# A change to a kernel

A Trainium2 kernel in Tile for eight cores. Each change is traced through the code before it is run; then its result is given, and at the end why.

## The inputs

From the reference program:

~~~python
D_MODEL = 1024
BATCH = 1
SEQ = 1024
DEPTH = 1
N_META = 16
Q_BLOCK = 128
N_DIFF_HEADS = 4
DIFF_QK_DIM = 64
DIFF_V_DIM = 2 * DIFF_QK_DIM
DIFF_WIDTH = N_DIFF_HEADS * DIFF_V_DIM
N_SB_HEADS = 8
SB_HEAD_DIM = 64
SB_WIDTH = N_SB_HEADS * SB_HEAD_DIM
MIX_WIDTH = DIFF_WIDTH + SB_WIDTH
PROJ_SIZES = (
    N_DIFF_HEADS * 2 * DIFF_QK_DIM,
    N_DIFF_HEADS * 2 * DIFF_QK_DIM,
    N_DIFF_HEADS * DIFF_V_DIM,
    N_SB_HEADS * SB_HEAD_DIM,
    N_SB_HEADS * SB_HEAD_DIM,
    N_SB_HEADS * SB_HEAD_DIM,
)
PROJ_WIDTH = sum(PROJ_SIZES)
D_FF = 2816
CONV_WIDTH = 3
EPS = 1e-6
kernel_name = "hymba_diffattn_stickbreaking_convffn"
_drawn_inputs = setup_float32
def setup_float32(seed: int = 0) -> dict:
    key = jax.random.key(0)
    ks = jax.random.split(key, 16)
    f32 = jnp.float32
    nrm = lambda k, shape, s: jax.random.normal(k, shape, f32) * s
    return {
        "x": nrm(ks[0], (BATCH, SEQ, D_MODEL), 1.0),
        "meta_tokens": nrm(ks[1], (N_META, D_MODEL), 1.0),
        "g_attn": 1.0 + nrm(ks[2], (DEPTH, D_MODEL), 0.02),
        "w_in": nrm(ks[3], (DEPTH, D_MODEL, PROJ_WIDTH), D_MODEL ** -0.5),
        "lam_q1": nrm(ks[4], (DEPTH, DIFF_QK_DIM), 0.1),
        "lam_k1": nrm(ks[5], (DEPTH, DIFF_QK_DIM), 0.1),
        "lam_q2": nrm(ks[6], (DEPTH, DIFF_QK_DIM), 0.1),
        "lam_k2": nrm(ks[7], (DEPTH, DIFF_QK_DIM), 0.1),
        "g_diff": 1.0 + nrm(ks[8], (DEPTH, DIFF_V_DIM), 0.02),
        "g_sb": 1.0 + nrm(ks[9], (DEPTH, SB_HEAD_DIM), 0.02),
        "w_out": nrm(ks[10], (DEPTH, MIX_WIDTH, D_MODEL), MIX_WIDTH ** -0.5),
        "g_ffn": 1.0 + nrm(ks[11], (DEPTH, D_MODEL), 0.02),
        "w_up": nrm(ks[12], (DEPTH, D_MODEL, 2 * D_FF), D_MODEL ** -0.5),
        "conv_w": nrm(ks[13], (DEPTH, CONV_WIDTH, 2 * D_FF), CONV_WIDTH ** -0.5),
        "conv_b": nrm(ks[14], (DEPTH, 2 * D_FF), 0.01),
        "w_down": nrm(ks[15], (DEPTH, D_FF, D_MODEL), D_FF ** -0.5),
        "g_final": 1.0 + nrm(jax.random.fold_in(key, 99), (D_MODEL,), 0.02),
    }
def setup_float32(seed=0):
    import zlib
    import numpy as np
    out = dict(_drawn_inputs(seed))
    spreads = {}
    factors = {'lam_k1': 3.76,
     'lam_q2': 3.955,
     'g_diff': 5.873,
     'g_sb': 4.522,
     'g_ffn': 4.637,
     'conv_b': 8.0,
     'g_final': 2.858}
    for name, (base, spread) in spreads.items():
        noise = np.random.default_rng([zlib.crc32(name.encode()), seed]).standard_normal(out[name].shape)
        drawn = base * np.exp(spread * noise) if base else spread * noise
        out[name] = __import__('jax').numpy.asarray(drawn.astype(out[name].dtype))
    for name, factor in factors.items():
        out[name] = (out[name] * factor).astype(out[name].dtype)
    return out
def setup_inputs():
    return {k: jnp.asarray(v).astype(jnp.bfloat16) for k, v in setup_float32(0).items()}
~~~

## The kernel

This version passes the check below.

~~~python
import math
import numpy as np
import ml_dtypes
from concourse import mybir
import concourse.bass as bass
BF = mybir.dt.bfloat16
F32 = mybir.dt.float32
ALU = mybir.AluOpType
ACT = mybir.ActivationFunctionType
AX = mybir.AxisListType
ENG = mybir.EngineType
P = 128
L = 1040
LP = 1152
NM = 16
D = 1024
KC = D // P
DFF = 2816
NJ = DFF // P
NT = 9
EPS = 1e-6
LAM_INIT = 0.8 - 0.6 * math.exp(-0.3 * 0)
NEG = -1e30
TH = 64
T = TH + 2
CW = 512
CLO = (NM, NM + CW)
NP_ = NJ // 2
def input_shard_spec():
    return {}
def _tables():
    bf = ml_dtypes.bfloat16
    r = np.arange(P)
    mask_s = np.where(r[None, :] > r[:, None], NEG, 0.0)
    mask_t = np.where(r[:, None] > r[None, :], NEG, 0.0)
    mask_ts = np.where(r[:, None] >= r[None, :], NEG, 0.0)
    nincl = np.where(r[:, None] >= r[None, :], -1.0, 0.0)
    w = np.zeros((P, 256))
    w[:, 128] = 1.0
    w[:, 160] = 1.0
    b64 = np.kron(np.eye(2), np.ones((64, 64))) / 64.0
    b128 = np.ones((P, P)) / 128.0
    b1024 = np.ones((P, P)) / 1024.0
    parts = (("mask_ts", mask_ts), ("mask_s", mask_s), ("mask_t", mask_t), ("nincl", nincl), ("w", w),
             ("b64", b64), ("b128", b128), ("b1024", b1024))
    const = np.concatenate([a for _, a in parts], axis=1)
    offs = {}
    o = 0
    for name, a in parts:
        offs[name] = (o, a.shape[1])
        o += a.shape[1]
    t = np.arange(L)
    hi, lo = (t // 8) * 8, t % 8
    alq = np.zeros((8, 4, L))
    alk = np.zeros((8, 4, L))
    sel = np.zeros((8, P, T + 2))
    for c in range(8):
        s = 4.0 ** -(c // 2 + 1)
        alq[c, 0] = 1
        alq[c, 1] = 1
        alq[c, 2] = -s * hi
        alq[c, 3] = -s * lo
        alk[c, 0] = s * hi
        alk[c, 1] = s * lo
        alk[c, 2] = 1
        alk[c, 3] = 1
        for j in range(TH):
            sel[c, j, 2 + j] = 1.0
        for j in range(2):
            sel[c, TH + j, j] = 1.0 if c == 0 else 0.0
            sel[c, TH + 2 + j, j] = 0.0 if c == 0 else 1.0
        sel[c, :, T] = (r // 64 == c % 2)
    ksel = np.zeros((64, LP))
    blk = np.arange(LP) // P
    for rr in range(9):
        ksel[rr] = np.where(rr > blk, -1.0, 0.0)
        ksel[32 + rr] = ksel[rr]
    return ksel.astype(bf), np.eye(P).astype(bf), const.astype(bf), offs, alq.astype(bf), alk.astype(bf), sel.astype(bf)
def kernel(tc, ins, outs):
    nc = tc.nc
    out = outs[0]
    V, S, G, TE, SP = nc.vector, nc.scalar, nc.gpsimd, nc.tensor, nc.sync
    ksel, idt, const, offs, alq, alk, selt = _tables()
    ksel_d = nc.inline_tensor(ksel, name="k_ksel")
    id_d = nc.inline_tensor(idt, name="k_id")
    const_d = nc.inline_tensor(const, name="k_const")
    alq_d = nc.inline_tensor(alq, name="k_alq")
    alk_d = nc.inline_tensor(alk, name="k_alk")
    sel_d = nc.inline_tensor(selt, name="k_sel")
    x = ins["x"].rearrange("o s d -> (o s) d")
    meta = ins["meta_tokens"]
    w_in = ins["w_in"].rearrange("o k n -> (o k) n").rearrange("(c p) n -> p c n", p=P)
    w_up = ins["w_up"].rearrange("o k n -> (o k) n").rearrange("(c p) n -> p c n", p=P)
    w_out = ins["w_out"].rearrange("o k n -> (o k) n").rearrange("(c p) n -> p c n", p=P)
    w_dn = ins["w_down"].rearrange("o k n -> (o k) n").rearrange("(c p) n -> p c n", p=P)
    cp = tc.alloc_tile_pool(name="const", bufs=1)
    mp = tc.alloc_tile_pool(name="main", bufs=1)
    pp = tc.alloc_tile_pool(name="psum", bufs=1, space=bass.MemoryType.PSUM)
    def wtile():
        return pp.tile([P, 512], F32, name="w", tag="w", bufs=5)
    def acctile():
        return pp.tile([P, 512], F32, name="acc", tag="acc", bufs=3)
    ctx = tc.manual_schedule()
    ctx.__enter__()
    idb = cp.tile([P, P], BF, name="idb")
    ident = idb[:]
    cst = cp.tile([P, const.shape[1]], BF, name="cst")
    def C(name):
        o, n = offs[name]
        return cst[:, o:o + n]
    w_off = offs["w"][0]
    ga = cp.tile([8, P], BF, name="ga")
    wv = mp.tile([P, KC, 192], BF, name="wv", tag="wv")
    wqk = mp.tile([P, KC, 256], BF, name="wqk", tag="wqk")
    row = lambda ap: ap.rearrange("o (c p) -> (o c) p", p=P)
    warm = mp.tile([P, 512], BF, name="warm", tag="spA")
    V.memset(warm[:], 0.0)
    apid = nc.scalar.partition_id()
    gpid = nc.gpsimd.partition_id()
    S.dma_start(ga[:], row(ins["g_attn"]))
    S.dma_start(wv[:, :, 64:192], w_in[:, :, bass.ds((apid >> 1) * 128 + 1024, 128)])
    S.dma_start(wv[:, :, 0:64], w_in[:, :, bass.ds(apid * 64 + 2560, 64)])
    S.preload_act_table(ACT.Softplus)
    G.dma_start(wqk[:, :, 0:64], w_in[:, :, bass.ds(gpid * 64, 64)])
    G.dma_start(wqk[:, :, 64:128], w_in[:, :, bass.ds(gpid * 64 + 1536, 64)])
    xa = mp.tile([P, 4, D], BF, name="xa", tag="xa")
    xb = mp.tile([P, 4, D], BF, name="xb", tag="xb")
    x8 = mp.tile([P, D], BF, name="x8", tag="x8")
    xt = [xa[:, i, :] for i in range(4)] + [xb[:, i, :] for i in range(4)] + [x8[:]]
    for i in range(NT):
        if i == 0:
            SP.dma_start(xt[i][0:NM, :], meta[:, :])
            SP.dma_start(xt[i][NM:P, :], x[0:P - NM, :])
        else:
            n = P if i < 8 else NM
            SP.dma_start(xt[i][:n, :], x[P * i - NM:P * i - NM + n, :])
        if i == 0:
            SP.dma_start(idb[:], id_d[:, :])
        if i == 3:
            spid = nc.sync.partition_id()
            SP.dma_start(wqk[:, :, 128:192], w_in[:, :, bass.ds(spid * 64 + 512, 64)])
            SP.dma_start(wqk[:, :, 192:256], w_in[:, :, bass.ds(spid * 64 + 2048, 64)])
    pw = pp.tile([P, 512], F32, name="w", tag="w", bufs=5)
    for i in range(12):
        TE.matmul(pw[:], lhsT=warm[:, 0:P], rhs=warm[:], start=True, stop=True)
    qk4 = mp.tile([P, 4, LP], BF, name="qk4", tag="qk4")
    q_aug, k_aug, q_s, k_st = (qk4[:, i, :] for i in range(4))
    V.memset(q_aug[64:128, :], 0.0)
    V.memset(k_aug[64:128, :], 0.0)
    V.memset(k_aug[96:97, :], 1.0)
    V.memset(q_s[0:64, :], 0.0)
    V.memset(k_aug[0:64, L:], 0.0)
    V.memset(k_st[64:128, L:], 0.0)
    epsc = cp.tile([P, 1], F32, name="epsc")
    V.memset(epsc[:], EPS)
    nhalf = cp.tile([P, 1], F32, name="nhalf")
    V.memset(nhalf[:], -0.5)
    ones = cp.tile([P, P], BF, name="ones")
    V.memset(ones[:], 1.0)
    vec = cp.tile([P, 256], BF, name="vec")
    V.memset(vec[:], 0.0)
    sel = cp.tile([P, T + 2], BF, name="sel")
    emask = cp.tile([P, 1], F32, name="emask")
    lamt = cp.tile([P, 4, 64], BF, name="lamt")
    xo = [cp.tile([P, D], BF, name="xoA"), cp.tile([P, D], BF, name="xoB")]
    SP.dma_start(q_aug[64:68, :L], alq_d[bass.ds(spid, 1), :, :].rearrange("o r l -> (o r) l"))
    SP.dma_start(k_aug[64:68, :L], alk_d[bass.ds(spid, 1), :, :].rearrange("o r l -> (o r) l"))
    SP.dma_start(k_st[0:64, :], ksel_d[:, :])
    SP.dma_start(cst[:], const_d[:, :])
    wo_t = mp.tile([P, KC, D], BF, name="wo_t", tag="wo")
    cw = ins["conv_w"].rearrange("o k n -> (o k) n")
    smalls = [(sel[:], sel_d[bass.ds(spid, 1), :, :].rearrange("o r l -> (o r) l")),
              (vec[8:16, 0:P], row(ins["g_ffn"])),
              (vec[16:17, 0:P], ins["g_diff"][:, :]),
              (vec[17:18, 0:64], ins["g_sb"][:, :]),
              (vec[17:18, 64:128], ins["g_sb"][:, :]),
              (vec[18:62, 0:P], row(ins["conv_b"])),
              (vec[62:106, 0:P], row(cw[0:1, :])),
              (vec[0:44, P:256], row(cw[1:2, :])),
              (vec[44:88, P:256], row(cw[2:3, :])),
              (vec[88:96, P:256], ins["g_final"].rearrange("(c p) -> c p", p=P))]
    for i, nm in enumerate(("lam_q1", "lam_q2", "lam_k1", "lam_k2")):
        smalls.append((lamt[:, i, :], ins[nm][0:1, :].broadcast_to([P, 64])))
    smalls += [(xo[0][0:TH, :], x[bass.ds(spid * TH, TH), :]),
               (xo[0][TH:TH + 2, :], meta[NM - 2:NM, :]),
               (xo[0][TH + 2:TH + 4, :], x[bass.ds(((spid + 15) % 16) * TH + TH - 2, 2), :]),
               (xo[1][0:T, :], x[bass.ds(spid * TH + (CW - 2), T), :])]
    for c in range(0, KC, 2):
        SP.dma_start(wo_t[:, c:c + 2, :], w_out[:, c:c + 2, :])
        for dst, src in smalls[:4]:
            SP.dma_start(dst, src)
        smalls = smalls[4:]
    for dst, src in smalls:
        SP.dma_start(dst, src)
    wu_t = {}
    wd_t = {}
    def load_up(g, view):
        wu_t[g] = view
        for h in range(2):
            for c in range(0, KC, 4):
                SP.dma_start(view[:, c:c + 4, h, :], w_up[:, c:c + 4, h * DFF + g * 256:h * DFF + (g + 1) * 256])
    def load_dn(g, view):
        vs = view if isinstance(view, list) else [view[:, 0, :], view[:, 1, :]]
        wd_t[g] = vs
        for j in range(2):
            SP.dma_start(vs[j], w_dn[:, g * 2 + j, :])
    def up_tile(tag):
        return mp.tile([P, KC, 2, 256], BF, name="wu", tag=tag)[:]
    def dn_tile(tag):
        return mp.tile([P, 2, D], BF, name="wd", tag=tag)[:]
    NE = 6
    for g in range(NE):
        load_up(g, up_tile(f"wu{g}"))
        load_dn(g, dn_tile(f"wd{g}"))
    pg = wtile()
    TE.matmul(pg[:, 0:8], lhsT=ga[:], rhs=idb[0:8, 0:8], start=True, stop=True)
    g_attn = cp.tile([P, 8], F32, name="g_attn")
    V.tensor_copy(g_attn[:], pg[:, 0:8])
    def wv_scale():
        for c in range(KC):
            V.tensor_scalar(wv[:, c, :], wv[:, c, :], g_attn[:, c:c + 1], None, op0=ALU.mult)
    xnT = mp.tile([P, KC, L], BF, name="xnT", tag="xnT")
    vall = mp.tile([P, NT, 258], BF, name="vall", tag="vall")
    V.memset(vall[:, 8, 0:256], 0.0)
    V.memset(vall[:, :, 256:257], 1.0)
    mtok = lambda i: P if i < 8 else NM
    rss = {}
    def norm_t(i):
        n = mtok(i)
        ss = mp.tile([P, 1], F32, name="ss", tag="ss", bufs=9)
        junk = mp.tile([P, D], BF, name="junk", tag="junk", bufs=1)
        S.activation(junk[:n, :], xt[i][:n, :], ACT.Square, accum_out=ss[:n, :])
        rs = mp.tile([P, 1], F32, name="rs", tag="rs", bufs=9)
        ms = mp.tile([P, 1], F32, name="ms", tag="ms", bufs=9)
        G.tensor_scalar(ms[:n, :], ss[:n, :], 1.0 / D, EPS, op0=ALU.mult, op1=ALU.add)
        G.tensor_tensor(rs[:n, :], ms[:n, :], nhalf[:n, 0:1], op=ALU.pow)
        rss[i] = rs
    dgs = {}
    def diag(i):
        n = mtok(i)
        dg = mp.tile([P, P], BF, name="dg", tag="dg", bufs=5)
        V.tensor_scalar(dg[:n, :n], idb[:n, :n], rss[i][:n, :], None, op0=ALU.mult)
        dgs[i] = dg
    def trans(i):
        n = mtok(i)
        dg = dgs[i]
        for h in range(2):
            pt = wtile()
            ptv = pt[:].rearrange("p (c t) -> p c t", c=4)
            for c in range(4):
                cc = h * 4 + c
                TE.matmul(ptv[:, c, :n], lhsT=xt[i][:n, cc * P:(cc + 1) * P], rhs=dg[:n, :n], start=True, stop=True)
            if h == 1 and i % 2 == 1:
                S.activation(xnT[:, h * 4:h * 4 + 4, i * P:i * P + n], ptv[:, :, :n], ACT.Copy)
            else:
                V.tensor_copy(xnT[:, h * 4:h * 4 + 4, i * P:i * P + n], ptv[:, :, :n])
    def vproj(i):
        n = mtok(i)
        pv = wtile()
        for c in range(KC):
            TE.matmul(pv[:n, :192], lhsT=xnT[:, c, i * P:i * P + n], rhs=wv[:, c, :], start=c == 0, stop=c == KC - 1)
        S.activation(vall[:n, i, 64:256], pv[:n, :192], ACT.Copy)
        G.tensor_copy(vall[:n, i, 0:64], vall[:n, i, 64:128])
    def qk_group(lo, hi):
        n = hi - lo
        pq = acctile()
        for c in range(KC):
            TE.matmul(pq[:, :n], lhsT=wqk[:, c, 0:128], rhs=xnT[:, c, lo:hi], start=(c == 0), stop=(c == KC - 1))
        V.tensor_scalar(q_s[64:128, lo:hi], pq[64:128, :n], 0.125, None, op0=ALU.mult)
        V.tensor_scalar(q_aug[0:64, lo:hi], pq[0:64, :n], 0.125, None, op0=ALU.mult)
        pk = acctile()
        for c in range(KC):
            TE.matmul(pk[:, :n], lhsT=wqk[:, c, 128:256], rhs=xnT[:, c, lo:hi], start=(c == 0), stop=(c == KC - 1))
        S.activation(k_st[64:128, lo:hi], pk[64:128, :n], ACT.Copy)
        S.activation(k_aug[0:64, lo:hi], pk[0:64, :n], ACT.Copy)
    def blocks(ch):
        lo = CLO[ch]
        res = []
        for b in range(5 if ch == 0 else 9):
            q0 = max(lo, b * P)
            c0 = q0 - lo
            n = CW - c0
            diag = b * P + P > lo
            m0 = q0 - b * P
            dn = min(P - m0, n) if diag else 0
            res.append((b, c0, n, m0, dn))
        return res
    spA = mp.tile([P, 1408], BF, name="spA", tag="spA")
    spB = mp.tile([P, 3456], BF, name="spB", tag="spB")
    sp_ap = {}
    def z_mm(pz, ch, b, c0, n, m0, dn, stop):
        q0 = CLO[ch] + c0
        TE.matmul(pz[:, :n], lhsT=k_st[:, b * P:(b + 1) * P], rhs=q_s[:, q0:q0 + n], start=True, stop=stop and not dn)
        if dn:
            TE.matmul(pz[:, :dn], lhsT=ident, rhs=C("mask_ts")[:, m0:m0 + dn], start=False, stop=stop)
    def z_ext(pz, stop):
        TE.matmul(pz[:, 16:18], lhsT=k_st[:, 0:P], rhs=q_s[:, 14:16], start=True, stop=False)
        TE.matmul(pz[:, 16:18], lhsT=ident, rhs=C("mask_ts")[:, 14:16], start=False, stop=stop)
    zoff = [0, 0]
    def z_units(ch):
        def unit(b, c0, n, m0, dn):
            buf = (spA, spB)[ch]
            o = zoff[ch]
            pz = wtile()
            z_mm(pz, ch, b, c0, n, m0, dn, True)
            nn = n
            if ch == 0 and b == 4:
                z_ext(pz, True)
                nn = n + 2
            S.activation(buf[:, o:o + nn], pz[:, :nn], ACT.Softplus)
            sp_ap[ch, b] = buf[:, o:o + nn]
            zoff[ch] += nn
        return [lambda a=a: unit(*a) for a in blocks(ch)]
    NMX = {0: 5, 1: 4}
    mpart = [mp.tile([P, 5, 3], F32, name=f"mpart{i}") for i in range(2)]
    negm = [mp.tile([P, 5], BF, name=f"negm{i}") for i in range(2)]
    for ch in range(2):
        V.memset(mpart[ch][:], -3e38)
        V.memset(negm[ch][:], 0.0)
    def max_units(ch):
        def unit(i, q0, qn, kend, pi, k0):
            kn = min(512, kend - k0)
            ps = wtile()
            m0 = max(k0, kend - qn)
            has = m0 < k0 + kn
            TE.matmul(ps[:qn, :kn], lhsT=q_aug[:, q0:q0 + qn], rhs=k_aug[:, k0:k0 + kn], start=True, stop=not has)
            if has:
                TE.matmul(ps[:qn, m0 - k0:kn], lhsT=ident[:, :qn], rhs=C("mask_s")[:, m0 - kend + qn:k0 + kn - kend + qn],
                          start=False, stop=True)
            V.reduce_max(mpart[ch][:qn, i, pi:pi + 1], ps[:qn, :kn], axis=AX.X)
        us = []
        for i in range(NMX[ch]):
            q0 = CLO[ch] + i * P if i < 4 else 0
            qn = P if i < 4 else NM
            kend = q0 + qn
            for pi, k0 in enumerate(range(0, kend, 512)):
                us.append(lambda a=(i, q0, qn, kend, pi, k0): unit(*a))
        us.append(lambda: V.tensor_reduce(negm[ch][:, 0:NMX[ch]], mpart[ch][:, 0:NMX[ch], :], axis=AX.X, op=ALU.max, negate=True))
        return us
    def run(us):
        for u in us:
            u()
    def weave(*lists):
        items = []
        for li, us in enumerate(lists):
            for k, u in enumerate(us):
                items.append(((k + 0.5) / len(us), li, u))
        for _, _, u in sorted(items, key=lambda t: t[:2]):
            u()
    def sched(*lists):
        items = []
        for li, (pos, step, us) in enumerate(lists):
            for k, u in enumerate(us):
                items.append((pos + step * k, li, u))
        for _, _, u in sorted(items, key=lambda t: t[:2]):
            u()
    def max_put(ch):
        lo = CLO[ch]
        pm = wtile()
        for i in range(4):
            TE.matmul(pm[:, i * P:(i + 1) * P], lhsT=negm[ch][:, i:i + 1].broadcast_to([P, P]), rhs=ident, start=True, stop=True)
        (S.copy if ch else V.tensor_copy)(q_aug[96:97, lo:lo + CW], pm[96:97, :])
        if ch == 0:
            pe = wtile()
            TE.matmul(pe[:, 0:NM], lhsT=negm[ch][:, 4:5].broadcast_to([P, P]), rhs=idb[:, 0:NM], start=True, stop=True)
            V.tensor_copy(q_aug[96:97, 0:NM], pe[96:97, 0:NM])
    def h_pass(ch):
        pc = wtile() if ch else acctile()
        bl = blocks(ch)
        for b, c0, n, m0, dn in bl:
            TE.matmul(pc[:, c0:], lhsT=cst[:, w_off + 128 - b:w_off + 256 - b], rhs=sp_ap[ch, b][:, :n],
                      start=b == bl[0][0], stop=b == bl[-1][0])
        hq = q_s[0:64, CLO[ch]:CLO[ch] + CW]
        (S.copy if ch else V.tensor_copy)(hq, pc[0:64, :])
        V.tensor_tensor(hq[32:64, :], pc[32:64, :], hq[32:64, :], op=ALU.subtract)
    slotA = cp.tile([P, 8, 2, T], BF, name="slotA")
    recvA = cp.tile([P, 8, 2, T], BF, name="recvA")
    slotB = [cp.tile([P, 8, T], BF, name=f"slotB{i}") for i in range(2)]
    recvB = [cp.tile([P, 8, T], BF, name=f"recvB{i}") for i in range(2)]
    slot = [[slotA[:, :, 0, :], slotA[:, :, 1, :]], [t[:] for t in slotB]]
    recv = [[recvA[:, :, 0, :], recvA[:, :, 1, :]], [t[:] for t in recvB]]
    def to_slot(ch, ty, writer):
        sl = slot[ch][ty]
        writer(sl[:, :, 2:T], lambda a: a[:, 0:CW].rearrange("p (s t) -> p s t", s=8))
        put_halo(ch, ty)
    def put_halo(ch, ty):
        sl = slot[ch][ty]
        V.tensor_copy(sl[:, 1:8, 0:2], sl[:, 0:7, TH:T])
        if ch == 1:
            V.tensor_copy(sl[:, 0, 0:2], slot[0][ty][:, 7, TH:T])
    LAGA = 2
    def sb_steps(ch):
        bl = blocks(ch)
        st_ = {}
        pbs = {}
        def score(k):
            b, c0, n, m0, dn = bl[k]
            last = b == bl[-1][0]
            ps = wtile()
            z_mm(ps, ch, b, c0, n, m0, dn, False)
            TE.matmul(ps[:, :n], lhsT=C("nincl"), rhs=sp_ap[ch, b][:, :n], start=False, stop=True)
            nn = n
            if ch == 0 and last:
                z_ext(ps, False)
                TE.matmul(ps[:, 16:18], lhsT=C("nincl"), rhs=sp_ap[ch, b][:, 16:18], start=False, stop=True)
                nn = n + 2
            pb = mp.tile([P, 528], BF, name="pb", tag="pb", bufs=6)
            S.activation(pb[:, :nn], ps[:, :nn], ACT.Exp)
            pbs[k] = pb
        def val(k):
            b, c0, n, m0, dn = bl[k]
            sv = lambda bb: vall[:, bb, 0:128]
            if k == 0:
                st_["po"] = acctile()
            po = st_["po"]
            TE.matmul(po[:, c0:], lhsT=sv(b), rhs=pbs[k][:, :n], start=k == 0, stop=k == len(bl) - 1)
            if ch == 0 and k == len(bl) - 1:
                pe = wtile()
                TE.matmul(pe[:, 0:2], lhsT=sv(0), rhs=pbs[k][:, 16:18], start=True, stop=True)
                V.tensor_scalar(slot[0][1][:, 0, 0:2], pe[:, 0:2], emask[:, 0:1], None, op0=ALU.mult)
        def step(k):
            if k < len(bl):
                score(k)
            if k >= LAGA:
                val(k - LAGA)
        def fin():
            to_slot(ch, 1, lambda o, v: V.tensor_scalar(o, v(st_["po"]), emask[:, 0:1], None, op0=ALU.mult))
        return [lambda k=k: step(k) for k in range(len(bl) + LAGA)] + [fin]
    def diff_steps(ch):
        bl = blocks(ch)
        lo = CLO[ch]
        pa = []
        pbs = {}
        ext = {}
        def score(k):
            b, c0, n, m0, dn = bl[k]
            ps = wtile()
            TE.matmul(ps[:, :n], lhsT=k_aug[:, b * P:(b + 1) * P], rhs=q_aug[:, lo + c0:lo + CW], start=True, stop=not dn)
            if dn:
                TE.matmul(ps[:, :dn], lhsT=ident, rhs=C("mask_t")[:, m0:m0 + dn], start=False, stop=True)
            nn = n
            if ch == 0 and k == len(bl) - 1:
                TE.matmul(ps[:, 16:18], lhsT=k_aug[:, 0:P], rhs=q_aug[:, 14:16], start=True, stop=False)
                TE.matmul(ps[:, 16:18], lhsT=ident, rhs=C("mask_t")[:, 14:16], start=False, stop=True)
                nn = n + 2
            pb = mp.tile([P, 528], BF, name="pb", tag="pb", bufs=6)
            if c0:
                G.memset(pb[:, 0:16], 0.0)
            S.activation(pb[:, 16:16 + nn], ps[:, :nn], ACT.Exp)
            pbs[k] = pb
        def val(k):
            b, c0, n, m0, dn = bl[k]
            last = k == len(bl) - 1
            if k == 0:
                pa.extend(acctile()[:, 0:258].rearrange("p (j d) -> p j d", j=2) for _ in range(2))
            for j in range(c0 // P, 4):
                o = 16 + j * P - c0
                p0 = 0 if o >= 16 else 96
                TE.matmul(pa[j // 2][p0:P, j % 2, :], lhsT=pbs[k][:, o + p0:o + P], rhs=vall[:, b, 128:257],
                          start=k == 0 and j % 2 == 0, stop=False)
            for h in range(2):
                if k == len(bl) - 3 + 2 * h:
                    TE.matmul(pa[h][:, 0, 0:1], lhsT=cst[:, w_off:w_off + P], rhs=ones[:, 0:1], start=False, stop=True)
            if ch == 0 and last:
                pe = wtile()
                TE.matmul(pe[:, 0:2], lhsT=ones[:], rhs=pbs[k][:, 32:34], start=True, stop=True)
                TE.matmul(pe[:, 2:4], lhsT=vall[:, 0, 128:256], rhs=pbs[k][:, 32:34], start=True, stop=True)
                ext["pe"] = pe
        def step(k):
            if k < len(bl):
                score(k)
            if k >= LAGA:
                val(k - LAGA)
        fs = {}
        def fin1():
            rl = mp.tile([P, 6], F32, name="rl", tag="rl", bufs=1)
            on = fs["on"] = mp.tile([P, 4, P], BF, name="on", tag="on", bufs=1)
            if ch == 0:
                V.reciprocal(rl[:, 4:6], ext["pe"][:, 0:2])
                V.tensor_tensor(slot[0][0][:, 0, 0:2], ext["pe"][:, 2:4], rl[:, 4:6], op=ALU.mult)
            for h in range(2):
                V.reciprocal(rl[:, 2 * h:2 * h + 2], pa[h][:, :, 128])
            for j in range(4):
                if j < 2:
                    S.activation(on[:, j, :], pa[0][:, j, 0:P], ACT.Copy, scale=rl[:, j:j + 1])
                else:
                    V.tensor_scalar(on[:, j, :], pa[1][:, j - 2, 0:P], rl[:, j:j + 1], None, op0=ALU.mult)
        def fin2():
            pt = fs["pt"] = [wtile(), wtile()]
            for h in range(2):
                for j in range(2):
                    TE.matmul(pt[h][:, j * P:(j + 1) * P], lhsT=fs["on"][:, 2 * h + j, :], rhs=ident, start=True, stop=True)
            sl = slot[ch][0]
            for h in range(2):
                o, v = sl[:, 4 * h:4 * h + 4, 2:T], pt[h][:, 0:256].rearrange("p (s t) -> p s t", s=4)
                if h == 0:
                    S.activation(o, v, ACT.Copy)
                else:
                    V.tensor_copy(o, v)
            put_halo(ch, 0)
        return [lambda k=k: step(k) for k in range(len(bl) + LAGA)] + [fin1, fin2]
    def wqk_scale():
        for c in range(KC):
            V.tensor_scalar(wqk[:, c, :], wqk[:, c, :], g_attn[:, c:c + 1], None, op0=ALU.mult)
    norm_t(0)
    norm_t(1)
    diag(0)
    trans(0)
    norm_t(2)
    diag(1)
    trans(1)
    norm_t(3)
    wv_scale()
    diag(2)
    vproj(0)
    trans(2)
    norm_t(4)
    vproj(1)
    diag(3)
    trans(3)
    norm_t(5)
    norm_t(6)
    diag(4)
    wqk_scale()
    diag(5)
    trans(4)
    vproj(2)
    norm_t(7)
    norm_t(8)
    vproj(3)
    diag(6)
    trans(5)
    qk_group(0, 512)
    vproj(4)
    diag(7)
    diag(8)
    trans(6)
    qk_group(512, 640)
    vproj(5)
    trans(7)
    trans(8)
    qk_group(640, 1040)
    sched((0, 1, z_units(0) + z_units(1)), (0.5, 0.8, max_units(0) + max_units(1)), (7.6, 1, [lambda: h_pass(0), lambda: max_put(0)]),
          (0.7, 2, [lambda i=i: vproj(i) for i in (6, 7, 8)]))
    h_pass(1)
    S.preload_act_table_set("natural_log_exp_and_others")
    load_up(6, up_tile("xa"))
    load_dn(6, dn_tile("wqk"))
    load_up(7, up_tile("xb"))
    load_dn(7, [mp.tile([P, D], BF, name="wd7a", tag="x8")[:], mp.tile([P, D], BF, name="wd7b", tag="wv")[:]])
    load_dn(9, dn_tile("junk"))
    wux = mp.tile([P, 2, KC, 2, 256], BF, name="wux", tag="xnT")
    load_up(8, wux[:, 0])
    load_up(9, wux[:, 1])
    V.tensor_copy(emask[:], sel[:, T:T + 1])
    vcol = cp.tile([P, 256], F32, name="vcol")
    gds = cp.tile([P, 2], F32, name="gds")
    gff = cp.tile([P, KC, T], BF, name="gff")
    gfi = cp.tile([P, KC, TH], BF, name="gfi")
    lprod = cp.tile([P, 2, 64], F32, name="lprod")
    lsum = cp.tile([P, 2], F32, name="lsum")
    nlam = cp.tile([P, 1], F32, name="nlam")
    lam_e = cp.tile([P, 2], F32, name="lam_e")
    g_ffn = vcol[:, 8:16]
    cb = vcol[:, 18:62]
    cws = [vcol[:, 62:106], vcol[:, 128:172], vcol[:, 172:216]]
    g_fin = vcol[:, 216:224]
    def vec_setup():
        pt = wtile()
        TE.matmul(pt[:, 0:P], lhsT=vec[:, 0:P], rhs=ident, start=True, stop=True)
        TE.matmul(pt[:, P:256], lhsT=vec[:, P:256], rhs=ident, start=True, stop=True)
        V.tensor_copy(vcol[:], pt[:, 0:256])
        V.tensor_scalar(gds[:, 0:1], vcol[:, 16:17], 1.0 - LAM_INIT, None, op0=ALU.mult)
        V.tensor_copy(gds[:, 1:2], vcol[:, 17:18])
        V.tensor_copy(gff[:], g_ffn[:, :, None].broadcast_to([P, KC, T]))
        V.tensor_copy(gfi[:], g_fin[:, :, None].broadcast_to([P, KC, TH]))
        V.tensor_tensor(lprod[:], lamt[:, 0:2, :], lamt[:, 2:4, :], op=ALU.mult)
        V.tensor_reduce(lsum[:], lprod[:], axis=AX.X, op=ALU.add)
        S.activation(lam_e[:], lsum[:], ACT.Exp)
        V.tensor_sub(nlam[:], lam_e[:, 1:2], lam_e[:, 0:1])
        V.tensor_scalar(nlam[:], nlam[:], -LAM_INIT, None, op0=ALU.add)
    st = [{}, {}]
    def rms_col(src, n):
        me = mp.tile([P, 12], F32, name="me", tag="me", bufs=2)
        V.tensor_scalar(me[:T, :n], src, EPS, None, op0=ALU.add)
        rm = mp.tile([P, 12], BF, name="rm", tag="rm", bufs=2)
        G.tensor_tensor(rm[:T, :n], me[:T, :n], nhalf[:T, 0:1].broadcast_to([T, n]), op=ALU.pow)
        return rm
    def mix_alloc(ch):
        s = st[ch]
        s["cat"] = mp.tile([P, 8, T], BF, name="cat", tag="cat", bufs=1)
        s["sq"] = mp.tile([P, 8, T], BF, name="sq", tag="sq", bufs=1)
        s["mT"] = mp.tile([P, 8, T], BF, name="mT", tag="mT", bufs=1)
        s["rr"] = [None, None]
        s["hp"] = [None, None]
        s["hT"] = mp.tile([P, 8, T], BF, name=f"hT{ch}")
    def mix_a(ch, ty):
        s = st[ch]
        rv = recv[ch][ty]
        hs = slice(4 * ty, 4 * ty + 4)
        cat = s["cat"][:, hs, :]
        if ty == 0:
            V.scalar_tensor_tensor(cat, rv[:, 1::2, :], nlam[:, 0:1], rv[:, 0::2, :], op0=ALU.mult, op1=ALU.add)
        else:
            V.tensor_add(cat, rv[:, 0::2, :], rv[:, 1::2, :])
        V.tensor_tensor(s["sq"][:, hs, :], cat, cat, op=ALU.mult)
    def mix_ms0():
        s = st[0]
        rln = mp.tile([P, 8, T], F32, name="rln", tag="rln", bufs=1)
        for h in range(2):
            pt = wtile()
            TE.matmul(pt[:, :4 * T], lhsT=C("b128" if h == 0 else "b64"), rhs=s["sq"][:, 4 * h:4 * h + 4, :], start=True, stop=True)
            S.activation(rln[:, 4 * h:4 * h + 4, :].rearrange("p a t -> p (a t)"), pt[:, :4 * T], ACT.Ln, bias=epsc[:])
        S.activation(rln[:], rln[:], ACT.Exp, scale=-0.5)
        s["rr"] = [rln[:, 0:4, :], rln[:, 4:8, :]]
    def mix_ms1(ty):
        s = st[1]
        pt = wtile()
        for c in range(4):
            if ty == 0:
                TE.matmul(pt[:T, c:c + 1], lhsT=s["sq"][:, c, :], rhs=C("b128")[:, 0:1], start=True, stop=True)
            else:
                TE.matmul(pt[:T, 2 * c:2 * c + 2], lhsT=s["sq"][:, 4 + c, :], rhs=C("b64")[:, 0::64], start=True, stop=True)
        n = 4 if ty == 0 else 8
        s["rm", ty] = rms_col(pt[:T, 0:n], n)
    def mix_rr1(ty):
        s = st[1]
        rm = s["rm", ty]
        pr = wtile()
        for c in range(4):
            if ty == 0:
                TE.matmul(pr[:, c * T:(c + 1) * T], lhsT=rm[:T, c:c + 1].broadcast_to([T, P]), rhs=idb[:T, :T], start=True, stop=True)
            else:
                for u in range(2):
                    TE.matmul(pr[u * 64:(u + 1) * 64, c * T:(c + 1) * T],
                              lhsT=rm[:T, 2 * c + u:2 * c + u + 1].broadcast_to([T, 64]), rhs=idb[:T, :T], start=True, stop=True)
        s["rr"][ty] = pr[:, :4 * T].rearrange("p (c t) -> p c t", c=4)
    def mix_m(ch, ty):
        s = st[ch]
        hs = slice(4 * ty, 4 * ty + 4)
        V.scalar_tensor_tensor(s["mT"][:, hs, :], s["cat"][:, hs, :], gds[:, ty:ty + 1], s["rr"][ty], op0=ALU.mult, op1=ALU.mult)
    def mix_x(ch, h):
        s = st[ch]
        hp = s["hp"][h] = acctile() if ch or not h else wtile()
        for n_ in range(4):
            sl = slice((h * 4 + n_) * P, (h * 4 + n_ + 1) * P)
            dst = hp[:, n_ * T:(n_ + 1) * T]
            if ch == 0:
                TE.matmul(dst, lhsT=xo[0][:TH + 4, sl], rhs=sel[:TH + 4, 0:T], start=n_ == 0, stop=False)
            else:
                TE.matmul(dst, lhsT=xo[1][:T, sl], rhs=idb[:T, 0:T], start=n_ == 0, stop=False)
    def mix_b(ch, h, tys, last):
        s = st[ch]
        hp = s["hp"][h]
        cs = [4 * ty + c for ty in tys for c in range(4)]
        for n_ in range(4):
            sl = slice((h * 4 + n_) * P, (h * 4 + n_ + 1) * P)
            for c in cs:
                TE.matmul(hp[:, n_ * T:(n_ + 1) * T], lhsT=wo_t[:, c, sl], rhs=s["mT"][:, c, :], start=False,
                          stop=last and c == cs[-1] and n_ == 3)
    def mix_be(ch, h):
        s = st[ch]
        hp = s["hp"][h]
        hs = slice(4 * h, 4 * h + 4)
        if h == 0:
            s["sq2"] = mp.tile([P, 8, T], BF, name="sq2", tag="sq", bufs=1)
        hT, sq2 = s["hT"], s["sq2"]
        V.tensor_copy(hT[:, hs, :].rearrange("p a t -> p (a t)"), hp[:, :4 * T])
        V.tensor_tensor(sq2[:, hs, :], hT[:, hs, :], hT[:, hs, :], op=ALU.mult)
    def mix_c(ch):
        s = st[ch]
        hg = mp.tile([P, 8, T], BF, name="hg", tag="cat", bufs=1)
        V.tensor_tensor(hg[:], s["hT"][:], gff[:], op=ALU.mult)
        pss = wtile()
        s["hg"] = hg
        if ch == 0:
            for n_ in range(KC):
                TE.matmul(pss[:, :T], lhsT=C("b1024"), rhs=s["sq2"][:, n_, :], start=n_ == 0, stop=n_ == KC - 1)
            r2 = mp.tile([P, T], F32, name="r2", tag="r2")
            r2b = mp.tile([P, T], BF, name="r2b", tag="r2b")
            S.activation(r2[:], pss[:, :T], ACT.Ln, bias=epsc[:])
            S.activation(r2b[:], r2[:], ACT.Exp, scale=-0.5)
            s["r2"] = r2b[:]
        else:
            for n_ in range(KC):
                TE.matmul(pss[:T, 0:1], lhsT=s["sq2"][:, n_, :], rhs=C("b1024")[:, 0:1], start=n_ == 0, stop=n_ == KC - 1)
            s["rm2"] = rms_col(pss[:T, 0:1], 1)
    def mix_d(ch):
        s = st[ch]
        if ch == 1:
            pr = wtile()
            TE.matmul(pr[:, :T], lhsT=s["rm2"][:T, 0:1].broadcast_to([T, P]), rhs=idb[:T, :T], start=True, stop=True)
            s["r2"] = pr[:, :T]
        xn2 = mp.tile([P, 8, T], BF, name=f"xn2{ch}")
        V.tensor_tensor(xn2[:], s["hg"][:], s["r2"][:, None, :].broadcast_to([P, 8, T]), op=ALU.mult)
        s["xn2"] = xn2
    def ffn_start(ch):
        s = st[ch]
        s["y"] = acctile()
        for n_ in range(KC):
            TE.matmul(s["y"][:, n_ * TH:(n_ + 1) * TH], lhsT=ident, rhs=s["hT"][:, n_, 2:T], start=n_ == 0, stop=False)
        s["a"] = {}
    def up(ch, g):
        s = st[ch]
        pu = wtile()
        puv = pu[:, 0:4 * T].rearrange("p (a t) -> p a t", a=4)
        for a in range(4):
            jj, h = a // 2, a % 2
            for c in range(KC):
                TE.matmul(puv[:, a, :], lhsT=wu_t[g][:, c, h, jj * P:(jj + 1) * P], rhs=s["xn2"][:, c, :],
                          start=c == 0, stop=c == KC - 1)
        s["pu", g] = pu
    def up_post(ch, g):
        s = st[ch]
        pu = s["pu", g]
        u2 = mp.tile([P, 2, 2, TH], BF, name="u2", tag="u2", bufs=4)
        u0 = mp.tile([P, 2, 2, TH], BF, name="u0", tag="u0", bufs=3)
        m1 = mp.tile([P, 2, 2, TH], BF, name="m1", tag="m1", bufs=2)
        m2 = mp.tile([P, 2, 2, TH], BF, name="m2", tag="m2", bufs=2)
        pv4 = pu[:, 0:4 * T].rearrange("p (j h t) -> p j h t", j=2, h=2)
        for a in range(4):
            jj, h = a // 2, a % 2
            k = h * NJ + 2 * g + jj
            S.activation(u0[:, jj, h, :], pv4[:, jj, h, 0:TH], ACT.Identity, scale=cws[0][:, k:k + 1], bias=cb[:, k:k + 1])
        for m, tap in ((m1, 1), (m2, 2)):
            wb = cws[tap].rearrange("p (h j) -> p j h", h=2)[:, 2 * g:2 * g + 2, :, None].broadcast_to([P, 2, 2, TH])
            V.tensor_tensor(m[:], pv4[:, :, :, tap:tap + TH], wb, op=ALU.mult)
        V.tensor_tensor(m1[:], m1[:], u0[:], op=ALU.add)
        V.tensor_tensor(u2[:], m1[:], m2[:], op=ALU.add)
        s["u2", g] = u2
    def glu(ch, g):
        s = st[ch]
        u2 = s["u2", g]
        sg = mp.tile([P, 2, TH], BF, name="sg", tag="sg", bufs=3)
        S.activation(sg[:], u2[:, :, 0], ACT.Silu)
        a = mp.tile([P, 2, TH], BF, name="act", tag="act", bufs=6)
        V.tensor_tensor(a[:], sg[:], u2[:, :, 1], op=ALU.mult)
        s["a"][g] = a
    def down(ch, g):
        s = st[ch]
        for jj in range(2):
            for n_ in range(KC):
                TE.matmul(s["y"][:, n_ * TH:(n_ + 1) * TH], lhsT=wd_t[g][jj][:, n_ * P:(n_ + 1) * P], rhs=s["a"][g][:, jj, :],
                          start=False, stop=g == NP_ - 1 and jj == 1 and n_ == KC - 1)
    def fin_a(ch):
        s = st[ch]
        yv = s["y"][:].rearrange("p (c t) -> p c t", c=KC)
        s["ysq"] = mp.tile([P, KC, TH], BF, name="ysq", tag="sq", bufs=1)
        S.activation(s["ysq"][:], yv, ACT.Square)
        s["yg"] = mp.tile([P, KC, TH], BF, name="yg", tag="mT", bufs=1)
        V.tensor_tensor(s["yg"][:], yv, gfi[:], op=ALU.mult)
    def fin_b(ch):
        s = st[ch]
        ps = wtile()
        for hc in range(2):
            for n_ in range(KC):
                TE.matmul(ps[hc * TH:(hc + 1) * TH, 0:1], lhsT=s["ysq"][:, n_, :], rhs=ones[:, 0:1], start=n_ == 0, stop=n_ == KC - 1)
        fm = mp.tile([P, 1], F32, name="fm", tag="fm")
        V.tensor_scalar(fm[:], ps[:, 0:1], 1.0 / D, EPS, op0=ALU.mult, op1=ALU.add)
        s["fr"] = mp.tile([P, 1], F32, name="fr", tag="fr")
        G.tensor_tensor(s["fr"][:], fm[:], nhalf[:, 0:1], op=ALU.pow)
        s["yp"] = [wtile(), wtile()]
        for n_ in range(KC):
            hc, u = n_ // 4, n_ % 4
            TE.matmul(s["yp"][u // 2][hc * TH:(hc + 1) * TH, (u % 2) * P:(u % 2 + 1) * P], lhsT=s["yg"][:, n_, :], rhs=ident,
                      start=True, stop=True)
    def fin_c(ch):
        s = st[ch]
        s["yo"] = mp.tile([P, 512], BF, name="yo", tag=f"yo{ch}")
        V.tensor_scalar(s["yo"][:, 0:256], s["yp"][0][:, 0:256], s["fr"][:, 0:1], None, op0=ALU.mult)
        S.activation(s["yo"][:, 256:512], s["yp"][1][:, 0:256], ACT.Copy, scale=s["fr"][:, 0:1])
    def store(ch, every, eng):
        ov = out.rearrange("o (z r t) d -> (o z) t r d", z=2, r=8)
        for hc in range(2):
            eng[hc].dma_start(ov[ch, :, :, hc * 512:(hc + 1) * 512], every[hc * TH:(hc + 1) * TH, :, :])
    cctx = tc.collective(replica_groups=[list(range(8))], shared_outs=[recvA[:], recvB[0][:], recvB[1][:]], sems=3)
    cc = cctx.__enter__()
    r0, r1, r2 = cc.sems
    fl = lambda t: t[:].rearrange("p r y t -> p r (y t)")
    incs = {}
    def send_sb():
        incs[1] = cc.remote_dma_broadcast_einops(recvB[1][:], slotB[1][:], remote_sem=r1, rearrange="R p S f -> S p R f")
    def hook_a():
        cc.wait_inc(r0, incs[0], acquire=[recvA[:]])
        mix_alloc(0)
        mix_a(0, 0)
        mix_a(0, 1)
        mix_ms0()
    def hook_m():
        mix_m(0, 0)
        mix_m(0, 1)
    def hook_b(h):
        mix_x(0, h)
        mix_b(0, h, (0, 1), True)
        mix_be(0, h)
    def send_a():
        incs[0] = cc.remote_dma_broadcast_einops(fl(recvA), fl(slotA), remote_sem=r0, rearrange="R p S f -> S p R f")
    d0, d1 = diff_steps(0), diff_steps(1)
    sb1 = sb_steps(1) + [send_sb]
    D0 = 13.2
    sched((0, 1, sb_steps(0)), (2.5, 1, d0[:-2]), (9.3, 1.3, [d0[-2], d0[-1], send_a]), (3.1, 1, [lambda: max_put(1)]), (6.1, 1, [vec_setup]),
          (5.7, 1, sb1), (D0, 1, d1[:-2]), (D0 + 3.2, 1, [hook_a]), (D0 + 5.2, 1, [hook_m]),
          (D0 + 6.2, 1, [lambda: hook_b(0), lambda: hook_b(1)]), (D0 + 8.4, 1, [lambda: mix_c(0)]), (D0 + 10.2, 1, [lambda: mix_d(0)]))
    d1[-2]()
    ffn_start(0)
    def send_diff():
        incs[2] = cc.remote_dma_broadcast_einops(recvB[0][:], slotB[0][:], remote_sem=r2, rearrange="R p S f -> S p R f")
    seq = [(c, g) for c in range(2) for g in range(NP_)]
    LAG = 4
    ev = [None, None]
    def send(ch, tag, eng):
        ev[ch] = mp.tile([P, 8, 512], BF, name=f"ev{ch}", tag=tag)
        with tc.collective(replica_groups=[list(range(8))], shared_outs=[ev[ch][:]], sems=1) as c2:
            (rv,) = c2.sems
            inc = c2.remote_dma_broadcast_einops(ev[ch][:], st[ch]["yo"][:], remote_sem=rv, repeat="R p f -> S p R f")
            c2.wait_inc(rv, inc, acquire=[ev[ch][:]])
        store(ch, ev[ch], eng)
    for i in range(len(seq) + LAG):
        if i == 0:
            cc.wait_inc(r1, incs[1], acquire=[recvB[1][:]])
            mix_alloc(1)
            mix_a(1, 1)
        if i == NP_:
            ffn_start(1)
        if i < len(seq):
            up(*seq[i])
        if i == 0:
            d1[-1]()
            send_diff()
            S.preload_act_table(ACT.Silu)
        if i == 1:
            mix_ms1(1)
            mix_x(1, 0)
            mix_x(1, 1)
        if i == 4:
            mix_rr1(1)
            mix_m(1, 1)
        if i == 5:
            mix_ms1(0)
        if i == 7:
            mix_rr1(0)
            mix_m(1, 0)
        if i == 8:
            for h in range(2):
                mix_b(1, h, (0,), True)
                mix_be(1, h)
        if i == 9:
            mix_c(1)
        if i == 10:
            mix_d(1)
        if i < len(seq):
            up_post(*seq[i])
        if 1 <= i <= len(seq):
            glu(*seq[i - 1])
        if i == 2:
            cc.wait_inc(r2, incs[2], acquire=[recvB[0][:]])
            mix_a(1, 0)
            cctx.__exit__(None, None, None)
            late = [up_tile("qk4"), dn_tile("spB"), dn_tile("spA")]
            V.memset(late[0][0:1, 0, 0, 0:1], 0.0)
            load_up(10, late[0])
            load_dn(8, late[1])
            load_dn(10, late[2])
        if i == 5:
            mix_b(1, 0, (1,), False)
            mix_b(1, 1, (1,), False)
        if i >= LAG:
            down(*seq[i - LAG])
        if i == NP_ + LAG:
            fin_a(0)
        if i == NP_ + LAG + 2:
            fin_b(0)
        if i == NP_ + LAG + 3:
            fin_c(0)
            send(0, "wo", (SP, SP))
    fin_a(1)
    fin_b(1)
    fin_c(1)
    send(1, "wu0", (SP, S))
    ctx.__exit__(None, None, None)
    pp.release()
    mp.release()
    cp.release()
~~~

## The check

Each version is built for the chip and then run in the instruction-level simulator with its race detector on. The run must end, and the outputs must be finite and agree with the reference within bounds. A version can fail by a data race, a semaphore race, a deadlock, NaN or inf, wrong values, a read of memory that it has not written, or a refusal by the build. The simulator fills memory that was never written with NaN and refuses most reads of bytes that still belong to an earlier tile. Tile gives a tile its slot at its first write; tiles of one tag take their slots in the order in which the code first writes them, while other ready work may be reordered; a deadlock over slots is found when the kernel is built.

## Change 1, to the kernel above

~~~diff
--- before.py
+++ after.py
@@ -115,12 +115,10 @@
     row = lambda ap: ap.rearrange("o (c p) -> (o c) p", p=P)
     warm = mp.tile([P, 512], BF, name="warm", tag="spA")
     V.memset(warm[:], 0.0)
-    apid = nc.scalar.partition_id()
+    S.preload_act_table(ACT.Softplus)
     gpid = nc.gpsimd.partition_id()
-    S.dma_start(ga[:], row(ins["g_attn"]))
-    S.dma_start(wv[:, :, 64:192], w_in[:, :, bass.ds((apid >> 1) * 128 + 1024, 128)])
-    S.dma_start(wv[:, :, 0:64], w_in[:, :, bass.ds(apid * 64 + 2560, 64)])
-    S.preload_act_table(ACT.Softplus)
+    G.dma_start(wv[:, :, 64:192], w_in[:, :, bass.ds((gpid >> 1) * 128 + 1024, 128)])
+    G.dma_start(wv[:, :, 0:64], w_in[:, :, bass.ds(gpid * 64 + 2560, 64)])
     G.dma_start(wqk[:, :, 0:64], w_in[:, :, bass.ds(gpid * 64, 64)])
     G.dma_start(wqk[:, :, 64:128], w_in[:, :, bass.ds(gpid * 64 + 1536, 64)])
     xa = mp.tile([P, 4, D], BF, name="xa", tag="xa")
@@ -136,7 +134,8 @@
             SP.dma_start(xt[i][:n, :], x[P * i - NM:P * i - NM + n, :])
         if i == 0:
             SP.dma_start(idb[:], id_d[:, :])
-        if i == 3:
+            SP.dma_start(ga[:], row(ins["g_attn"]))
+        if i == 4:
             spid = nc.sync.partition_id()
             SP.dma_start(wqk[:, :, 128:192], w_in[:, :, bass.ds(spid * 64 + 512, 64)])
             SP.dma_start(wqk[:, :, 192:256], w_in[:, :, bass.ds(spid * 64 + 2048, 64)])
@@ -216,9 +215,6 @@
     TE.matmul(pg[:, 0:8], lhsT=ga[:], rhs=idb[0:8, 0:8], start=True, stop=True)
     g_attn = cp.tile([P, 8], F32, name="g_attn")
     V.tensor_copy(g_attn[:], pg[:, 0:8])
-    def wv_scale():
-        for c in range(KC):
-            V.tensor_scalar(wv[:, c, :], wv[:, c, :], g_attn[:, c:c + 1], None, op0=ALU.mult)
     xnT = mp.tile([P, KC, L], BF, name="xnT", tag="xnT")
     vall = mp.tile([P, NT, 258], BF, name="vall", tag="vall")
     V.memset(vall[:, 8, 0:256], 0.0)
@@ -250,10 +246,8 @@
             for c in range(4):
                 cc = h * 4 + c
                 TE.matmul(ptv[:, c, :n], lhsT=xt[i][:n, cc * P:(cc + 1) * P], rhs=dg[:n, :n], start=True, stop=True)
-            if h == 1 and i % 2 == 1:
-                S.activation(xnT[:, h * 4:h * 4 + 4, i * P:i * P + n], ptv[:, :, :n], ACT.Copy)
-            else:
-                V.tensor_copy(xnT[:, h * 4:h * 4 + 4, i * P:i * P + n], ptv[:, :, :n])
+            V.tensor_tensor(xnT[:, h * 4:h * 4 + 4, i * P:i * P + n], ptv[:, :, :n],
+                            g_attn[:, h * 4:h * 4 + 4, None].broadcast_to([P, 4, n]), op=ALU.mult)
     def vproj(i):
         n = mtok(i)
         pv = wtile()
@@ -261,14 +255,16 @@
             TE.matmul(pv[:n, :192], lhsT=xnT[:, c, i * P:i * P + n], rhs=wv[:, c, :], start=c == 0, stop=c == KC - 1)
         S.activation(vall[:n, i, 64:256], pv[:n, :192], ACT.Copy)
         G.tensor_copy(vall[:n, i, 0:64], vall[:n, i, 64:128])
-    def qk_group(lo, hi):
+    def q_unit(lo, hi):
         n = hi - lo
-        pq = acctile()
+        pq = wtile()
         for c in range(KC):
             TE.matmul(pq[:, :n], lhsT=wqk[:, c, 0:128], rhs=xnT[:, c, lo:hi], start=(c == 0), stop=(c == KC - 1))
         V.tensor_scalar(q_s[64:128, lo:hi], pq[64:128, :n], 0.125, None, op0=ALU.mult)
         V.tensor_scalar(q_aug[0:64, lo:hi], pq[0:64, :n], 0.125, None, op0=ALU.mult)
-        pk = acctile()
+    def k_unit(lo, hi):
+        n = hi - lo
+        pk = wtile()
         for c in range(KC):
             TE.matmul(pk[:, :n], lhsT=wqk[:, c, 128:256], rhs=xnT[:, c, lo:hi], start=(c == 0), stop=(c == KC - 1))
         S.activation(k_st[64:128, lo:hi], pk[64:128, :n], ACT.Copy)
@@ -365,7 +361,7 @@
             TE.matmul(pe[:, 0:NM], lhsT=negm[ch][:, 4:5].broadcast_to([P, P]), rhs=idb[:, 0:NM], start=True, stop=True)
             V.tensor_copy(q_aug[96:97, 0:NM], pe[96:97, 0:NM])
     def h_pass(ch):
-        pc = wtile() if ch else acctile()
+        pc = wtile()
         bl = blocks(ch)
         for b, c0, n, m0, dn in bl:
             TE.matmul(pc[:, c0:], lhsT=cst[:, w_off + 128 - b:w_off + 256 - b], rhs=sp_ap[ch, b][:, :n],
@@ -499,9 +495,6 @@
                     V.tensor_copy(o, v)
             put_halo(ch, 0)
         return [lambda k=k: step(k) for k in range(len(bl) + LAGA)] + [fin1, fin2]
-    def wqk_scale():
-        for c in range(KC):
-            V.tensor_scalar(wqk[:, c, :], wqk[:, c, :], g_attn[:, c:c + 1], None, op0=ALU.mult)
     norm_t(0)
     norm_t(1)
     diag(0)
@@ -510,7 +503,6 @@
     diag(1)
     trans(1)
     norm_t(3)
-    wv_scale()
     diag(2)
     vproj(0)
     trans(2)
@@ -518,32 +510,41 @@
     vproj(1)
     diag(3)
     trans(3)
+    diag(4)
+    vproj(2)
+    trans(4)
     norm_t(5)
     norm_t(6)
-    diag(4)
-    wqk_scale()
-    diag(5)
-    trans(4)
-    vproj(2)
+    q_unit(0, 512)
+    k_unit(0, 512)
     norm_t(7)
     norm_t(8)
-    vproj(3)
+    q_unit(512, 640)
+    k_unit(512, 640)
+    diag(5)
     diag(6)
-    trans(5)
-    qk_group(0, 512)
-    vproj(4)
-    diag(7)
-    diag(8)
-    trans(6)
-    qk_group(512, 640)
-    vproj(5)
-    trans(7)
-    trans(8)
-    qk_group(640, 1040)
-    sched((0, 1, z_units(0) + z_units(1)), (0.5, 0.8, max_units(0) + max_units(1)), (7.6, 1, [lambda: h_pass(0), lambda: max_put(0)]),
-          (0.7, 2, [lambda i=i: vproj(i) for i in (6, 7, 8)]))
+    exp_table = lambda: S.preload_act_table_set("natural_log_exp_and_others")
+    sp_table = lambda: S.preload_act_table(ACT.Softplus)
+    def diags():
+        diag(7)
+        diag(8)
+    cctx = tc.collective(replica_groups=[list(range(8))], shared_outs=[recvA[:], recvB[0][:], recvB[1][:]], sems=3)
+    cc = cctx.__enter__()
+    r0, r1, r2 = cc.sems
+    fl = lambda t: t[:].rearrange("p r y t -> p r (y t)")
+    incs = {}
+    def send_a():
+        incs[0] = cc.remote_dma_broadcast_einops(fl(recvA), fl(slotA), remote_sem=r0, rearrange="R p S f -> S p R f")
+    d0, d1 = diff_steps(0), diff_steps(1)
+    sched((0, 1, z_units(0) + [exp_table]), (0.5, 0.8, max_units(0)), (0.4, 1, [lambda: vproj(3), lambda: vproj(4)]),
+          (2.2, 1.4, [lambda: trans(5), diags, lambda: trans(6), lambda: trans(7), lambda: trans(8)]),
+          (6.2, 1, [lambda: h_pass(0)]), (6.8, 1, [lambda: max_put(0)]),
+          (6.4, 1, [lambda: vproj(i) for i in (5,)]), (7.4, 1, [lambda: q_unit(640, 1040), lambda: k_unit(640, 1040)]),
+          (8, 1, sb_steps(0)), (9.6, 1, d0[:-2] + [sp_table]), (16.6, 1.3, [d0[-2], d0[-1], send_a]),
+          (9.9, 1.2, [lambda i=i: vproj(i) for i in (6, 7, 8)]),
+          (16.9, 1, z_units(1) + [exp_table]), (15.5, 0.9, max_units(1)))
     h_pass(1)
-    S.preload_act_table_set("natural_log_exp_and_others")
+    max_put(1)
     load_up(6, up_tile("xa"))
     load_dn(6, dn_tile("wqk"))
     load_up(7, up_tile("xb"))
@@ -641,7 +642,7 @@
         V.scalar_tensor_tensor(s["mT"][:, hs, :], s["cat"][:, hs, :], gds[:, ty:ty + 1], s["rr"][ty], op0=ALU.mult, op1=ALU.mult)
     def mix_x(ch, h):
         s = st[ch]
-        hp = s["hp"][h] = acctile() if ch or not h else wtile()
+        hp = s["hp"][h] = acctile() if ch else wtile()
         for n_ in range(4):
             sl = slice((h * 4 + n_) * P, (h * 4 + n_ + 1) * P)
             dst = hp[:, n_ * T:(n_ + 1) * T]
@@ -773,11 +774,6 @@
         ov = out.rearrange("o (z r t) d -> (o z) t r d", z=2, r=8)
         for hc in range(2):
             eng[hc].dma_start(ov[ch, :, :, hc * 512:(hc + 1) * 512], every[hc * TH:(hc + 1) * TH, :, :])
-    cctx = tc.collective(replica_groups=[list(range(8))], shared_outs=[recvA[:], recvB[0][:], recvB[1][:]], sems=3)
-    cc = cctx.__enter__()
-    r0, r1, r2 = cc.sems
-    fl = lambda t: t[:].rearrange("p r y t -> p r (y t)")
-    incs = {}
     def send_sb():
         incs[1] = cc.remote_dma_broadcast_einops(recvB[1][:], slotB[1][:], remote_sem=r1, rearrange="R p S f -> S p R f")
     def hook_a():
@@ -793,14 +789,12 @@
         mix_x(0, h)
         mix_b(0, h, (0, 1), True)
         mix_be(0, h)
-    def send_a():
-        incs[0] = cc.remote_dma_broadcast_einops(fl(recvA), fl(slotA), remote_sem=r0, rearrange="R p S f -> S p R f")
-    d0, d1 = diff_steps(0), diff_steps(1)
     sb1 = sb_steps(1) + [send_sb]
-    D0 = 13.2
-    sched((0, 1, sb_steps(0)), (2.5, 1, d0[:-2]), (9.3, 1.3, [d0[-2], d0[-1], send_a]), (3.1, 1, [lambda: max_put(1)]), (6.1, 1, [vec_setup]),
-          (5.7, 1, sb1), (D0, 1, d1[:-2]), (D0 + 3.2, 1, [hook_a]), (D0 + 5.2, 1, [hook_m]),
-          (D0 + 6.2, 1, [lambda: hook_b(0), lambda: hook_b(1)]), (D0 + 8.4, 1, [lambda: mix_c(0)]), (D0 + 10.2, 1, [lambda: mix_d(0)]))
+    D0 = 7.5
+    M0 = 5.0
+    PRE = 0
+    sched((0, 1, [vec_setup]), (0.1, 1, sb1), (D0, 1, d1[:-2]), (M0, 1, [hook_a]), (M0 + 2, 1, [hook_m]),
+          (M0 + 3, 1, [lambda: hook_b(0), lambda: hook_b(1)]), (M0 + 5.2, 1, [lambda: mix_c(0)]), (M0 + 7, 1, [lambda: mix_d(0)]))
     d1[-2]()
     ffn_start(0)
     def send_diff():
~~~

### Trace

1. Hunks in order.
- Start: `wv` loads move from the S queue to the G queue under `gpid`; the Softplus preload comes first.
- `ga` moves to SP after `idb`; `spid` moves from i==3 to i==4.
- `wv_scale` and `wqk_scale` go; `trans` multiplies by `g_attn` while evacuating PSUM.
- `qk_group` splits into `q_unit` and `k_unit` on tag w; `h_pass(0)` also uses w.
- The prologue is reordered; one large `sched` now holds the z, max, trans, vproj and q/k units, `sb_steps(0)` and `d0`.
- The collective opens earlier; `max_put(1)` follows `h_pass(1)`.
- `mix_x(0, h)` always uses w; the second `sched` loses `sb_steps(0)` and `d0`; `PRE` is unused.

2. Start loads. `apid` has no remaining reader: both `wv` slices use `gpid`, defined the line before. `spid` is defined in the i loop at 4, and its first use outside that block is `alq_d[bass.ds(spid, 1), ...]`, after the loop. `ga` is written by SP before `pg`'s matmul reads it. These names are all bound.

3. Scaling. Does folding g into `xnT` equal folding it into the weights? The contraction index is (c, p). Scaling `xnT[p, c, :]` by `g_attn[p, c]` gives the same product as scaling `wv[p, c, :]` and `wqk[p, c, :]`, up to bf16 rounding. The instruction has one PSUM tensor, `ptv[:, :, :n]` as [P, 4, n], and one SBUF broadcast [P, 4, n]; the Trainium skill's PSUM page allows VectorE one PSUM tensor input. `g_attn` is written before the first `trans`. Legal and equivalent.

4. Prologue. `trans(0..4)` come before `q_unit(0, 512)` and `q_unit(512, 640)`, which need token columns up to 640, that is i = 0..4. Covered. `diag(5)` and `diag(6)` follow `norm_t(5)` and `norm_t(6)`. Live `dg` tiles at tag depth 5: diag 6, 7, 8 make three, since `trans(5)` comes before `diags`. No slot pressure there.

5. First `sched`, positions by hand. `blocks(0)` has 5 entries, so `z_units(0) + [exp_table]` sit at 0, 1, 2, 3, 4, 5. They read `q_s` columns 16 to 528 plus 14 to 16, and `k_st` up to 640: written by the prologue units. The trans list starts at 2.2 with step 1.4:
- `trans(5)` 2.2
- `diags` 3.6
- `trans(6)` 5.0
- `trans(7)` 6.4
- `trans(8)` 7.8

`vproj(5)` is at 6.4, after 2.2: closed by that position.

6. Is `xnT` complete for the last q/k pair? `(7.4, 1, [lambda: q_unit(640, 1040), lambda: k_unit(640, 1040)])` puts q at 7.4 and k at 8.4. `q_unit` reads `rhs=xnT[:, c, lo:hi]` with lo = 640, hi = 1040. Who writes columns 1024 to 1040? Only `trans(8)`: i*P = 1024, n = NM = 16, `xnT[:, h*4:h*4+4, 1024:1040]`. It is at 7.8. `sorted(items, key=lambda t: t[:2])` emits 7.4 before 7.8, so the matmul is traced before the write to those 16 columns.

Does something else order or fill them? `xnT` has no memset, and its tag's later user `wux` comes after. The tracked dependency between the two becomes a write after a read, which keeps the wrong order. The other columns, 640 to 1024, come from `trans(5)`, `trans(6)`, `trans(7)` at 2.2, 5.0, 6.4. So `q_unit` streams 16 never-written columns of each of 8 chunks. The `k_unit` at 8.4 is after 7.8 and reads complete data.

7. `sb_steps(0)` runs at 8 onward: 5 + LAGA = 7 steps at 8..14, and `fin` at 15. Step 6 is at 14 and calls `val(4)`, which reads `emask[:, 0:1]` in `V.tensor_scalar(slot[0][1][:, 0, 0:2], pe[:, 0:2], emask[:, 0:1], ...)`; `fin` reads it again. The only writer is `V.tensor_copy(emask[:], sel[:, T:T + 1])`, placed after this `sched`, after `h_pass(1)` and the load_up/load_dn calls. Did a hunk move it? The hunk starting at old 518 ends at offset +1, and the next, old 641, starts at new 642, also +1. The region between is unchanged. Formerly `sb_steps(0)` ran in the second `sched`, after that line. Now `emask` is read with no write before it, a second independent fault of the same kind.

8. Remaining order. `h_pass(0)` at 6.2 follows the last z unit at 4; `max_put(0)` at 6.8 follows `max_units(0)`: windows i = 0..2 take one unit each, i = 3 has kend 528 and takes two, i = 4 takes one, plus the reduction, 7 units at 0.5 to 5.3. `d0` scores at 9.6 need `q_aug` row 96, written at 6.8. `vproj(6..8)` at 9.9, 11.1, 12.3 follow all transposes. `z_units(1)` at 16.9 follows the q and k units, so its only defect is inheriting `q_s` columns 1024 to 1040; the ch 1 range is 528 to 1040, so those are used.

9. Acc slots: `sb_steps(0)` takes one and `d0` two, three in all; `sb1` takes one after `fin` at 15, `d1` two after `d0`'s fin1 at 16.6. With q/k, `h_pass` and `mix_x(0)` moved to w, the acc order stays feasible. The send's names, `cc` and `incs`, are bound before the `sched` runs.

10. Weighing. Two reads precede their only writer on every schedule: the `xnT` columns 1024 to 1040 in `q_unit` at 7.4, and `emask` at 14. The first is met first. Memory behind both is unwritten at the read, so the forecast is a refusal or fault for reading never-written data, ahead of any NaN in the output. Whether the builder would object earlier to a read of a tile with no slot is not shown, and that leaves a small remainder for other letters.

Verdict before the run: it reads memory that it has not written, or goes out of bounds (chance of passing: 2 in 100).

### Result

The version read memory that it had not written, or went out of bounds.

~~~text
concourse.bass_interp.WorkerFailure: Worker process crashed during simulation: 1 (exit code 1), 2 (exit code 1), 3 (exit code 1), 4 (exit code 1), 5 (exit code 1), 6 (exit code 1), 7 (exit code 1), 8 (exit code 1)
Worker 1 raised RuntimeError: Attempt to read data for sbuf tensor xnT_250 (id: 39) accessed memory that's partially uninitialized
(The other workers' errors are in this exception's `raised`, and on stderr.)
~~~

## Trying a fix

Step 6 already found this fault: the unwritten part of `xnT_250` is columns 1024 to 1040, read by `q_unit(640, 1040)` at 7.4 before `trans(8)` at 7.8. Step 7's `emask`, hidden behind it, needs its writer before step 14; both orders are mended here.

~~~diff
--- before.py
+++ after.py
@@ -540,5 +540,6 @@
           (2.2, 1.4, [lambda: trans(5), diags, lambda: trans(6), lambda: trans(7), lambda: trans(8)]),
           (6.2, 1, [lambda: h_pass(0)]), (6.8, 1, [lambda: max_put(0)]),
-          (6.4, 1, [lambda: vproj(i) for i in (5,)]), (7.4, 1, [lambda: q_unit(640, 1040), lambda: k_unit(640, 1040)]),
+          (6.4, 1, [lambda: vproj(i) for i in (5,)]), (7.9, 1, [lambda: q_unit(640, 1040), lambda: k_unit(640, 1040)]),
+          (9, 1, [lambda: V.tensor_copy(emask[:], sel[:, T:T + 1])]),
           (8, 1, sb_steps(0)), (9.6, 1, d0[:-2] + [sp_table]), (16.6, 1.3, [d0[-2], d0[-1], send_a]),
           (9.9, 1.2, [lambda i=i: vproj(i) for i in (6, 7, 8)]),
@@ -554,5 +555,4 @@
     load_up(8, wux[:, 0])
     load_up(9, wux[:, 1])
-    V.tensor_copy(emask[:], sel[:, T:T + 1])
     vcol = cp.tile([P, 256], F32, name="vcol")
     gds = cp.tile([P, 2], F32, name="gds")
~~~

The q unit at 7.9 follows `trans(8)` at 7.8, and the k unit at 8.9 still precedes `max_units(1)` at 15.5. `emask` is written at 9, before its first use at 14, and `sel` is loaded before the `sched`. No tile is added. The acc count stays at three, and w tiles keep short lives. What remains is a fault of the early-opened collective or of the new order that the crash hid. Chance of passing: 85 in 100.

The patched version passed the check.

The pass confirms that both orders, mended together, suffice; the patched version was not run on a chip, and neither hunk was tested alone. The patch cures the fault and keeps the change; it gives up only the q unit's place before `trans(8)`, since the k unit at 8.4 already followed it. Starting the transpose list below 1.8 would also do for that pair. "needs its writer before step 14" should read position 14: the reader is step 6 of `sb_steps(0)`.

## Why change 1 failed

The deciding rule comes from the code and the message: dependencies follow the written order, so a write written later cannot feed an earlier read. `sched` sorts by position, and that sets the written order. Before the change, `trans(8)` stood directly before `qk_group(640, 1040)`, so every column was written first.

The second fault, which the crash would have hidden, falls under the same rule. The `emask` copy stayed behind `h_pass(1)` while `sb_steps(0)` moved ahead of it; before the change, the `sched` holding `sb_steps(0)` came after the copy.

A chip would be harmed too: `q_unit` would project leftover bytes into the q columns of the last 16 tokens, used by chunk 1.

The trace in hindsight. Step 6 decided it. Step 8's count of seven units holds: the kend values are 144, 272, 400, 528 and 16, and 0.5 + 6 × 0.8 = 5.3. Step 9's claim that the acc order stays feasible was not counted through; the pass of the patched version, which keeps those allocations, settles it for the build. Step 7's second fault was real in the order of the code, but the failing run's message does not show it; the patched version lacks it.

To carry over. When units are rescheduled by fractional positions, compute the position of the last producer of each consumer's full column range, the short tail block included, and check that one-off setup copies left outside the schedule still precede readers moved into it.
